# A change to a kernel

A Trainium2 kernel in raw Bass. Each change is traced through the code before it is run; then its result is given, and at the end why.

## The inputs

From the reference program:

~~~python
D_MODEL = 1024
BATCH = 1
SEQ = 1024
DEPTH = 2
GRID_W = 64
CTX_LEN = 256
CHUNK = 128
A_HEADS = 4
A_HEAD_DIM = 128
A_W = A_HEADS * A_HEAD_DIM
B_GROUPS = 4
B_GROUP_DIM = 128
B_W = B_GROUPS * B_GROUP_DIM
AB_IN = 3 * A_W + 2 * B_W
AB_OUT = A_W + B_W
C_HEADS = 16
C_KV_HEADS = 4
C_GROUP = C_HEADS // C_KV_HEADS
C_HEAD_DIM = 64
C_Q_W = C_HEADS * C_HEAD_DIM
C_KV_W = C_KV_HEADS * C_HEAD_DIM
C_IN = 2 * C_Q_W + 2 * C_KV_W
WINDOW = 128
Q_BLOCK = 128
ROPE_BASE = 10000.0
NORM_EPS = 1e-6
NEG_INF = -1e30
N_EVEN = (DEPTH + 1) // 2
N_ODD = DEPTH // 2
DEPTH_2 = 1
D_MIX = D_MODEL
ATTN_WIDTH = D_MIX // 2
HEAD_DIM = 64
N_HEADS = ATTN_WIDTH // HEAD_DIM
CONV_WIDTH = D_MIX - ATTN_WIDTH
CONV_GROUPS = CONV_WIDTH // HEAD_DIM
CONV_K = 31
D_IN = 3 * ATTN_WIDTH + N_HEADS + 2 * CONV_WIDTH
D_FF = int(math.ceil((8 * D_MODEL / 3) / 256) * 256)
N_MOD = 6
EPS = 1e-6
_drawn_inputs = setup_inputs
def setup_inputs(seed=0):
    out = dict(first_inputs(seed))
    for name, value in second_inputs(seed + 1).items():
        if name != "x":
            out[name + "_2"] = value
    return out
def setup_inputs(seed=0):
    import zlib
    import numpy as np
    out = dict(_drawn_inputs(seed))
    spreads = {}
    factors = {'ctx': 4.029,
     'norm_g': 7.674,
     'ada_b': 2.875,
     'v_norm_g': 8.0,
     'spatial_b': 8.0,
     'sink_logit': 8.0,
     'final_g': 2.745,
     'conv_b_2': 40.727,
     'conv_ln_g_2': 16.024,
     'conv_ln_b_2': 64.0,
     'mix_pre_g_2': 3.199,
     'mix_post_g_2': 10.475,
     'ffn_pre_g_2': 3.107,
     'ffn_post_g_2': 12.303,
     'ada_b_2': 3.614}
    for name, (base, spread) in spreads.items():
        noise = np.random.default_rng([zlib.crc32(name.encode()), seed]).standard_normal(out[name].shape)
        drawn = base * np.exp(spread * noise) if base else spread * noise
        out[name] = __import__('jax').numpy.asarray(drawn.astype(out[name].dtype))
    for name, factor in factors.items():
        out[name] = (out[name] * factor).astype(out[name].dtype)
    return out
~~~

## The kernel

This version passes the check below. Parts that the changes do not touch are left out, as marked.

~~~python
import math
from contextlib import ExitStack
import numpy as np
import concourse.bass as bass
from concourse import mybir
F32 = mybir.dt.float32
F32R = mybir.dt.float32r
ALU = mybir.AluOpType
ACT = mybir.ActivationFunctionType
AX = mybir.AxisListType
P = 128
D = 1024
KT = D // P
T = 1024
C = 256
HALF = 512
NB_T = T // P
EPS = 1e-6
NEG = -1e30
# ... lines 20 to 49 left out
def shape_tables():
# ... lines 51 to 55 left out
        both = np.concatenate([np.cos(ang) * s, -np.sin(ang) * s], axis=1)
# ... lines 57 to 60 left out
    both = np.concatenate([np.cos(ang) * s, -np.sin(ang) * s], axis=1)
# ... lines 62 to 71 left out
    left = np.where(m >= q, 0.0, -NEG)
# ... lines 73 to 81 left out
def plan():
# ... lines 83 to 87 left out
        tl.append(dict(kind=kind, name=name, layer=layer, group=group, part=part, ws=ws, kts=kts,
                       mid=mid, last=last, h=h, **kw))
# ... lines 90 to 92 left out
        tl.append(dict(kind=kind, name=name, **kw))
    def ada_beside(*vs):
        return [(v, k, x, slot("raw", ("ada", v, k, x), None)) for v in vs for k in range(KT) for x in range(2)]
    def adav(v, n, first=KT):
# ... lines 97 to 200 left out
    def ada_pool(v, half):
        tiles = [(v, k, x, slot("raw", ("ada", v, k, x), None)) for k in range(4 * half, 4 * half + 4) for x in range(2)]
# ... lines 203 to 319 left out
    def hidden(ch, p, w, last=True, **kw):
        lin(("fi", ch, p), "fi", ch, p, w, last=last, **kw)
    def hidden_out(ch, p, w, last=True, gs=(0, 1)):
# ... lines 323 to 340 left out
    def ada_half(half):
        tiles = [(11, k, x, slot("raw", ("ada", 11, k, x), None)) for k in range(4 * half, 4 * half + 4) for x in range(2)]
# ... lines 343 to 396 left out
def program(nc, a, marks, old):
    TL, SLOTS = plan()
    ctx = ExitStack()
    with ctx:
        slab = ctx.enter_context(nc.sbuf_tensor("slab", [P, 227328 // 4], F32))
        base = [None]
        def at(name, shape, dt, off):
            return nc.alloc_sbuf_tensor_at(name, [P] + shape, dt, offset=BASE + off)
        BASE = 1152
        HREG, WREG, XREG = 0, 81920, 122880
        MREG = 163840
        HXH, HXL = at("HXH", [KT, T], F32R, HREG), at("HXL", [KT, T], F32R, HREG + 32768)
        HCH, HCL = at("HCH", [KT, C], F32R, HREG + 65536), at("HCL", [KT, C], F32R, HREG + 73728)
# ... lines 410 to 435 left out
        IDF, IDR, ONF = small("IDF", [P]), small("IDR", [P], F32R), small("ONF", [P])
        MOD = small("MOD", [12, 2, KT])
        MX, SU, RC = ([small(f"{n}{b}", [4]) for b in range(2)] for n in ("MX", "SU", "RC"))
# ... lines 439 to 445 left out
        EX = o[0]
# ... lines 447 to 469 left out
        KS, VS = at("KS", [4, T + C], F32R, XREG), at("VS", [10, 4, P], F32R, XREG + 20480)
# ... lines 471 to 474 left out
        PB = [at(f"PB{b}", [4, 642], F32, HREG + 16384 + 10272 * b) for b in range(2)]
        PTH, PTL = at("PTH", [5, HALF], F32R, HREG + 36928), at("PTL", [5, HALF], F32R, HREG + 47168)
# ... lines 477 to 482 stand in the diff
        CSUM, CRST = at("CSUM", [T], F32, M), at("CRST", [T], F32, M + 4096)
        CSQ = [at(f"CSQ{b}", [T], F32, M + 8192 + 4096 * b) for b in range(2)]
# ... lines 485 to 510 left out
        PS = ctx.enter_context(nc.psum_tensor("PS", [P, 8, HALF], F32))
# ... lines 512 to 524 left out
        def did(semaphore, *names, by=1):
            counts[semaphore.name] = counts.get(semaphore.name, 0) + by
            for n in names:
                marks[n] = (semaphore, counts[semaphore.name])
        def so_far(semaphore):
            return counts[semaphore.name]
        def upto(*name):
            return of(*name)[1]
        def of(*name):
            name = name[0] if len(name) == 1 else name
            if not old:
                return products_done, 1
            s, v = old[name]
            return semaphores[s.name], v
# ... lines 539 to 542 left out
        products_done, scalar_done = sem("products_done"), sem("scalar_done")
        vector_done, gpsimd_done = sem("vector_done"), sem("gpsimd_done")
# ... lines 545 to 561 left out
        rq_loaded, g_loaded, ot_stored, nb_loaded = (
            [sem(f"{n}{b}") for b in range(2)]
            for n in ("rq_loaded", "g_loaded", "ot_stored", "nb_loaded"))
        HOME = {e["name"]: e["home"] for e in TL if e.get("home")}
# ... lines 566 to 625 left out
        PV_LAG, OTT_AT, OTA_AT = {"c": 3, "f": 2}, {"c": 11, "f": 13}, {"c": 13, "f": 14}
        PT_RING = {"c": 5, "f": 8}
        def spread(which):
            steps = 32 if which == "c" else 16
            tiles = {}
            for z in range(steps):
                n = tcount(z + 1, which) - tcount(z, which)
                for x, u in enumerate(AT[which][n]):
                    tiles.setdefault(4 * z + u, []).append((z, x))
# ... lines 635 to 640 stand in the diff
            return max(TB[which][z, x] for x in range(tile_count(z, which)))
        def weights_of(z, i4):
            return (PB2E, PB2O)[z % 2][z // 2 % 2][i4]
        def step_at(u, at, steps):
            z = (u - at) // 4
            return z if (u - at) % 4 == 0 and 0 <= z < steps else None
# ... lines 647 to 686 left out
        cur, only = 0, None
# ... lines 688 to 728 left out
        def bank(name, b, n=HALF, p0=0, p1=P):
# ... lines 730 to 754 left out
        def x_rows(part, tb, n=1):
# ... lines 756 to 773 left out
        CO_STARTS = (131, 132)
# ... lines 775 to 779 left out
        def store_out(queue, part, tb, x, g=slice(0, 2)):
# ... lines 781 to 786 left out
        def _(sp):
            with nc.allow_non_contiguous_dma(reason="small parameters"):
                sp.dma_start(IDF[:, :], a["t_ident"]).then_inc(rows_loaded, 16)
# ... lines 790 to 824 left out
            def load_q(b):
                kv, hf = b // 2, b % 2
                if b < 2:
                    for j in range(4):
                        sp.wait_ge(q_stored[j], upto("qst", ("q", 1, "h1"), j))
                if b == 1:
                    sp.wait_ge(products_done, upto("job", ("g", 1, "h1")))
                if b >= 2:
                    sp.wait_ge(products_done, upto("sc", "c", 16 * (b - 1) - 1))
                for x in range(2):
                    for half in range(2):
                        src = QXD[x][64 * half:64 * half + 64, 2 * kv:2 * kv + 2, hf * HALF:(hf + 1) * HALF]
                        for o_ in (slice(0, 64), slice(64, P)):
                            sp.dma_start(QS[b % 2][x][o_, half:4:2, :].bitcast(F32), src).then_inc(rq_loaded[b % 2], 16)
                            did(rq_loaded[b % 2], ("rql", b), by=16)
# ... lines 840 to 846 stand in the diff
                    sp.wait_ge(vector_done, upto("XW", 1))
                    sp.wait_ge(products_done, upto("job", ("g", 1, "h1")))
                sp.dma_start(GT[b % 2][:, :, :],
                             GD[:, 2 * kv:2 * kv + 2, hf * HALF:(hf + 1) * HALF]).then_inc(g_loaded[b % 2], 16)
                did(g_loaded[b % 2], ("gl", b), by=16)
            def load_qk(hd):
# ... lines 853 to 861 left out
                for dst, src in ((QH2, QHD), (QL2, QLD), (KS2, None)):
                    for o_, kd in ((slice(0, 64), KHD), (slice(64, P), KLD)):
                        sp.dma_start(dst[b][o_, :].bitcast(F32), (kd if src is None else src)[own_, p_, :]).then_inc(qk_loaded[b], 16)
                        did(qk_loaded[b], ("qkl", hd), by=16)
            def load_nb(hd):
                if hd >= 2:
                    sp.wait_ge(vector_done, upto("mx", "f", 4 * (2 * (hd - 2) + 1) + 3))
# ... lines 869 to 898 left out
            def load_rows(n):
                if n == 1:
                    sp.wait_ge(products_done, upto("sc", "c", 111))
                else:
                    sp.wait_ge(vector_done, upto("mx", "f", 55))
                for pair in range(4 if n == 1 else 2):
                    if n == 1:
                        sp.wait_ge(ot_stored[0], upto("ost", "c", 2 * pair))
                    elif pair == 0:
                        sp.wait_ge(ot_stored[0], upto("ost", "f", 0))
                        sp.wait_ge(ot_stored[1], upto("ost", "f", 1))
                    else:
                        sp.wait_ge(ot_stored[0], upto("ost", "f", 2))
                        sp.wait_ge(ot_stored[1], upto("ost", "f", 3, 0))
# ... lines 913 to 934 stand in the diff
                if f == 8:
                    store_v()
# ... lines 937 to 944 left out
                    load_rows(2)
# ... lines 946 to 1010 left out
        def _(pool):
            g = nc.gpsimd
            def split(n):
                r, m = RPOS[n], HALF
                pool.wait_ge(raw_loaded[r], upto("raw", n))
                if SLOTS[n][1][:2] == ("b2", "f"):
# ... lines 1017 to 1019 left out
                    g.tensor_tensor(WFL[:, :], RAW[:, r, 0:8 * KT], WFH[:, :].bitcast(F32), ALU.subtract).then_inc(gpsimd_done, 1)
# ... lines 1021 to 1042 left out
                g.tensor_tensor(WL[:, sw, 0:m], raw_of(n)[:, 0:m], WH[:, sw, 0:m].bitcast(F32), ALU.subtract).then_inc(gpsimd_done, 1)
# ... lines 1044 to 1060 left out
            def ada_tile(v, k, x, n):
                acc, cond = ada_acc(v, None, x)[:, :], CS[:, k, 2:3] if v >= 6 else CS[:, k, 0:1]
                pool.wait_ge(raw_loaded[RPOS[n]], upto("raw", n))
                if k == 0:
                    g.tensor_scalar(acc, raw_of(n), cond, 0.0, ALU.mult, ALU.add).then_inc(gpsimd_done, 1)
                else:
                    pool.wait_ge(gpsimd_done, so_far(gpsimd_done))
                    tmp = ATMP[1 if v < 8 else 0 if v < 11 else 2][:, :]
                    g.tensor_scalar(tmp, raw_of(n), cond, 0.0, ALU.mult, ALU.add).then_inc(gpsimd_done, 1)
                    did(gpsimd_done, ("ada_product", v, k, x))
                    pool.wait_ge(gpsimd_done, upto("ada_product", v, k, x))
                    g.tensor_tensor(acc, tmp, acc, ALU.add).then_inc(gpsimd_done, 1)
                did(gpsimd_done, ("ada_acc", v, None, k, x), ("rawfree", n))
            def page_weights(e):
# ... lines 1075 to 1083 left out
                def low(pg, i):
# ... lines 1085 to 1088 left out
                    g.tensor_tensor(WL[:, unit_slot(u), :], src, WH[:, unit_slot(u), :].bitcast(F32), ALU.subtract).then_inc(gpsimd_done, 1)
# ... lines 1090 to 1115 left out
            for e in TL:
# ... lines 1117 to 1146 left out
                ahead = [x["ws"][-1] for x in TL[:TL.index(e)] if x.get("ws")]
# ... lines 1148 to 1153 left out
                left = list(e["ada"])
                if left:
                    done[0] = left[-1][-1] + 1
                if e["kind"] == "attc":
                    pool.wait_ge(products_done, upto("job", ("adac", 5, 1)))
                    pool.wait_ge(vector_done, upto("kr", ("q", 1, "h1"), 3))
                    pool.wait_ge(products_done, upto("job", ("g", 1, "h1")))
# ... lines 1161 to 1176 stand in the diff
                            n = (4 * (s % 2) + i4 + 1) * P
                            pool.wait_ge(vector_done, upto("rc", "f", 4 * s + i4))
                            x = weights_of(s, i4)[:, :]
                            g.tensor_scalar(x, x, RC[s % 2][:, i4:i4 + 1], 1.0, ALU.mult, ALU.mult).then_inc(gpsimd_done, 1)
                            did(gpsimd_done, ("P", "f", s, i4))
                            if left and i4 in (0, 3):
                                ada_tile(*left.pop(0))
            split_until(len(SLOTS))
        @block.tensor
        def _(pe):
            mm = nc.tensor.matmul
            def three(out, wh, wl, xh, xl, first, last, group=True):
                kw = {} if group else {"skip_group_check": True}
                mm(out, wh, xh, start=first, stop=False, **kw)
                mm(out, wh, xl, start=False, stop=False, **kw)
                return mm(out, wl, xh, start=False, stop=last, **kw)
            def stat(name, n, part):
# ... lines 1194 to 1198 left out
                mm(bank(name, 0, w), ONF[:, :], sum_of(n, part)[:, 0:w], start=True, stop=True).then_inc(products_done, 1)
                did(products_done, ("job", name))
                if n == 2:
# ... lines 1202 to 1204 left out
                    mm(bank(name, 1, w), EPSM[:, :], SUM2[part][:, 0:w], start=False, stop=True).then_inc(products_done, 1)
# ... lines 1206 to 1315 left out
            for e in TL:
# ... lines 1317 to 1477 left out
                elif kind == "dft":
                    for x, r in enumerate((e["odd"], e["odd"] + 2)):
                        for q in range(2):
                            for i in range(2):
# ... lines 1482 to 1485 left out
                                for cs in range(2):
                                    w_ = slice(cs * 256, cs * 256 + 256)
# ... lines 1488 to 1495 left out
                elif kind == "dftc":
                    pe.wait_ge(vector_done, upto("AB", 9))
                    hc = [x[:, :, :].rearrange("p k c -> p (k c)") for x in (HCH, HCL)]
                    for kt in range(2):
                        n = e["ws"][kt]
                        pe.wait_ge(gpsimd_done, upto("w", n))
                        for cs in range(2):
                            w_ = slice(cs * 256, cs * 256 + 256)
# ... lines 1504 to 1518 left out
                elif kind == "yrows":
                    ch, half = e["ch"], e["half"]
                    off = PARTS[part][0] + half * 256
                    for k in range(KT):
                        pe.wait_ge(vector_done, upto("yadd", ch - 1, k // 4, part))
                        for t2 in range(2):
                            mm(bank(name, 2 * t2 + k // 4)[:, (k % 4) * P:(k % 4 + 1) * P],
                               Y[:, k, off + t2 * P:off + (t2 + 1) * P], IDF[:, :], is_transpose=True, start=k % 4 == 0, stop=False, skip_group_check=True)
                    for t2 in range(2):
# ... lines 1528 to 1536 left out
                        did(products_done, ("rows", part, 2 * half + t2), ("job", name),
                            *[("used", n) for w_ in e["wout"] for n in w_ if half + t2 == 2])
                elif kind == "attc":
# ... lines 1540 to 1545 stand in the diff
                            pe.wait_ge(*of("free", prev[name][1]))
                        if s < 32:
                            kv, i = s // 8, s % 8
# ... lines 1549 to 1554 stand in the diff
                            p0 = 1 if i in (0, 7) else 0
                            b0 = i - 1 if i > 0 else 0
                            nblk = 3 - p0
                            A_ = PS[:, sb, (1 + p0) * P:HALF]
                            kx = KS[:, kv, b0 * P:(b0 + nblk) * P]
                            mm(A_, qh, kx, start=True, stop=False, skip_group_check=True)
                            mm(A_, ql, kx, start=False, stop=True, skip_group_check=True)
                            B_ = PS[:, sb + 1, 0:256]
                            mm(B_, qh, KS[:, kv, T:T + C], start=True, stop=False)
                            ins = mm(B_, ql, KS[:, kv, T:T + C], start=False, stop=True)
                            hd = kv * 4 + h
                            if i == 0 or (h < 2 and i in (1, 7)):
                                sink = (PS[:, sb, p0 * P + 127:p0 * P + 128] if h < 2 else PS[:, sb + 1, 256:257])
# ... lines 1568 to 1591 stand in the diff
                            did(products_done, ("tr", "c", tb))
# ... lines 1593 to 1600 stand in the diff
                    for u in range(max(tiles) + PV_LAG["f"] + 1):
                        s, i4 = u // 4, u % 4
                        if u == 6:
                            conv_sums(("cvar", "x"), 2)
                        if u == min(tiles) + PV_LAG["f"]:
                            pe.wait_ge(*of("free", prev[name][1]))
                        if s < 16:
# ... lines 1608 to 1613 left out
                            else:
                                pe.wait_ge(vector_done, upto("mx", "f", u - 2))
                            pe.wait_ge(qk_loaded[hd % 2], upto("qkl", hd))
                            q = slice(i * P, (i + 1) * P)
                            for b in range(G + 1):
                                w_ = min(n - b * HALF, HALF)
# ... lines 1620 to 1628 left out
                        for z, j in tiles.get(u - PV_LAG["f"], []):
                            tb, hd, G = TB["f"][z, j], z // 2, z % 2
                            c0 = max(0, j - 4 * G) * P
                            last = j == 4 * G + 3
# ... lines 1633 to 1636 left out
                            pe.wait_ge(vector_done, upto("ptl", "f", tb))
                            mm(PS[:, 6 + z % 2, c0:HALF], VS2[hd % 2][:, j, :], PT2H[:, tb % PT_RING["f"], c0:HALF],
                               start=j == 0, stop=False, skip_group_check=True)
                            mm(PS[:, 6 + z % 2, c0:HALF], VS2[hd % 2][:, j, :], PT2L[:, tb % PT_RING["f"], c0:HALF],
                               start=False, stop=last, skip_group_check=True).then_inc(products_done, 1)
                            did(products_done, ("pvt", "f", tb), *([("pv", "f", z)] if last else []))
                        for z, j in tiles.get(u, []):
                            tb = TB["f"][z, j]
                            if tb >= 2:
                                pe.wait_ge(vector_done, upto("ptl", "f", tb - 2))
# ... lines 1647 to 1652 left out
                        if u in WO_STARTS:
                            if u == 71:
                                pe.wait_ge(vector_done, upto("mx", "f", 63))
                            lin_step(next(x for x in TL if x["name"] == ("wo", 0, "h0")), *WO_STARTS[u])
        @block.scalar
        def _(act):
            A = nc.scalar.activation
            stg, outn = [0], []
            def high_q(name, j):
                act.wait_ge(vector_done, upto("kr", name, j))
                at_ = QLINS.index(name)
# ... lines 1664 to 1672 left out
                act.dma_start(QXD[x][:, group * 4 + j, off:off + w], SQ[x][j][:, :].bitcast(F32)).then_inc(q_stored[j], 16)
                did(q_stored[j], ("qst", name, j), by=16)
# ... lines 1675 to 1680 stand in the diff
                did(scalar_done, ("pth", "c", tb))
            def weights_high2(z, j):
                tb, c0 = TB["f"][z, j], max(0, j - 4 * (z % 2)) * P
                act.wait_ge(products_done, upto("tr", "f", tb))
                if tb >= PT_RING["f"]:
                    act.wait_ge(products_done, upto("pvt", "f", tb - PT_RING["f"]))
                A(PT2H[:, tb % PT_RING["f"], c0:HALF], PS[:, 4 + tb % 2, c0:HALF], ACT.Copy).then_inc(scalar_done, 1)
                did(scalar_done, ("pth", "f", tb))
            def pv_act(z):
                act.wait_ge(products_done, upto("pv", "c", z))
                if z:
                    act.wait_ge(vector_done, upto("ota", z - 1))
# ... lines 1693 to 1712 left out
            def conv_square(j):
                act.wait_ge(vector_done, upto("cc", j))
                if j >= 2:
                    act.wait_ge(vector_done, upto("csqr", 1))
# ... lines 1717 to 1723 stand in the diff
                did(ot_stored[b % 2], ("ost", "c", b), by=16)
            def store_low(name):
# ... lines 1726 to 1732 left out
            def split_home(group, off, j, lo):
                if group == "v2":
                    return VSD[off + j * P:off + (j + 1) * P, :, lo, :]
                return {"q2": (QHD, QLD), "k2": (KHD, KLD)}[group][lo][:, j, off:off + HALF]
# ... lines 1737 to 1749 left out
            for e in TL:
# ... lines 1751 to 1754 left out
                if kind == "params":
# ... lines 1756 to 1773 left out
                    A(IDR[:, :], IDF[:, :], ACT.Copy).then_inc(scalar_done, 1)
# ... lines 1775 to 1798 left out
                elif kind == "sum":
                    n = e["n"]
                    w = PARTS[part][1]
                    for i, k in enumerate(e.get("ks", range(KT))):
# ... lines 1803 to 1813 left out
                        first = name in HOME and k == 0
                        A(sum_of(n, part)[:, 0:w] if first else tm(name, i, w), src, ACT.Square).then_inc(scalar_done, 1)
# ... lines 1816 to 2146 left out
                elif kind in ("abfetch", "abload"):
# ... lines 2148 to 2165 left out
                    hh = HXH[:, n, :] if n < 8 else HCH[:, 4 * (n - 8):4 * (n - 7), :].rearrange("p k c -> p (k c)")
# ... lines 2167 to 2286 left out
                elif kind == "attc":
                    tiles = spread("c")
                    for u in range(4 * 31 + OTT_AT["c"] + 1):
# ... lines 2290 to 2297 left out
                        if s < 32:
                            i = s % 8
                            lo = (128 if i in (0, 7) else 0) + h // 2
                            x = PB[s % 2][:, h, lo:641 + h // 2]
                            act.wait_ge(vector_done, upto("mx", "c", u))
                            A(x, x, ACT.Exp, scale=-1.0, bias=MX[s % 2][:, h:h + 1],
                              accum_out=SU[s % 2][:, h:h + 1]).then_inc(scalar_done, 1)
# ... lines 2305 to 2310 left out
                elif kind == "attf":
                    tiles = spread("f")
                    for u in range(4 * 15 + OTT_AT["f"] + 1):
# ... lines 2314 to 2323 left out
                        if s < 16:
                            n = (4 * (s % 2) + i4 + 1) * P
                            x = weights_of(s, i4)[:, :]
                            act.wait_ge(vector_done, upto("mx", "f", u))
                            A(x, x, ACT.Exp, scale=-1.0, bias=MX[s % 2][:, i4:i4 + 1],
                              accum_out=SU[s % 2][:, i4:i4 + 1]).then_inc(scalar_done, 1)
# ... lines 2330 to 2355 left out
        def _(dve):
            v = nc.vector
            def rope(name, j, off, w, dst=None):
# ... lines 2359 to 2371 left out
                v.tensor_tensor(x if dst is None else dst, x, y, ALU.add).then_inc(vector_done, 1)
                did(vector_done, ("kr", name, j), ("tm", (name, 2 * j + 1)), *([("tm", (name, 2 * j))] if dst is not None else []))
            def low_q(name, j):
                dve.wait_ge(scalar_done, upto("sq", name, j, 0))
                v.tensor_tensor(SQ[1][j][:, :], RX[j][:, :], SQ[0][j][:, :].bitcast(F32), ALU.subtract).then_inc(vector_done, 1)
                did(vector_done, ("sq", name, j, 1))
            def pv_dve(z):
# ... lines 2379 to 2383 left out
                o_ = OT[b % 2][:, :, i * P:(i + 1) * P]
                v.tensor_tensor(o_[0:64], src[0:64, 0, :, :], OTT[0:64, :, :], ALU.add).then_inc(vector_done, 1)
# ... lines 2386 to 2393 stand in the diff
                    dve.wait_ge(g_loaded[b % 2], upto("gl", b))
                    v.tensor_tensor(OT[b % 2][:, :, :], OT[b % 2][:, :, :], GT[b % 2][:, :, :], ALU.mult).then_inc(vector_done, 1)
                    did(vector_done, ("og", b))
# ... lines 2397 to 2411 left out
            def low_rows(n, part, ks):
                b = 0 if part == "h0" else 1
                for k in ks:
                    if part == "h0" and n == 1:
                        dve.wait_ge(gpsimd_done, upto("ada_acc", 10, None, KT - 1, 1))
                        if k == 1:
                            dve.wait_ge(products_done, upto("pvt", "c", TB["c"][31, 1]))
                        if k > 1:
                            dve.wait_ge(products_done, upto("pv", "c", 31))
                    if part == "h0" and n == 2:
                        if k >= 4:
                            dve.wait_ge(products_done, upto("tr", "f", TB["f"][15, {7: 4, 6: 6, 5: 7, 4: 7}[k]]))
# ... lines 2424 to 2426 left out
                    v.tensor_tensor(hs(part, k, 1), rows_of(n, part, k), hs(part, k, 0).bitcast(F32), ALU.subtract).then_inc(vector_done, 1)
# ... lines 2428 to 2430 left out
            for e in TL:
# ... lines 2432 to 2450 left out
                elif kind == "small":
                    dve.wait_ge(scalar_done, upto("swh"))
                    dve.wait_ge(scalar_done, upto("smallh"))
                    v.tensor_tensor(SWL[:, :, :].rearrange("p h q -> p (h q)"), bank(name, 0),
                                        SWH[:, :, :].rearrange("p h q -> p (h q)").bitcast(F32), ALU.subtract).then_inc(vector_done, 1)
                    did(vector_done, ("free", name))
                    v.tensor_tensor(CHL[:, :], CHRAW[:, :], CHH[:, :].bitcast(F32), ALU.subtract).then_inc(vector_done, 1)
                    did(vector_done, "small_split")
                elif kind == "adav":
                    vv, n = e["v"], e["n"]
                    for k in e["ks"]:
                        for x in range(2):
                            w_ = e["ws"][k]
                            dve.wait_ge(raw_loaded[RPOS[w_]], upto("raw", w_))
# ... lines 2465 to 2533 left out
                elif kind in ("stat", "statpost"):
# ... lines 2535 to 2538 left out
                    v.reciprocal(rstd_of(n, part, w), r_[:, 0:w]).then_inc(vector_done, 1)
                    did(vector_done, ("rstd", n, part))
                    dve.wait_ge(vector_done, so_far(vector_done))
                elif kind == "apply":
# ... lines 2543 to 2552 left out
                    def lo(i):
                        k = ks[i]
                        dve.wait_ge(scalar_done, upto("hi", n, part, k))
                        v.scalar_tensor_tensor(hs(part, k, 1), tm(name, i, w), shift(n, part, k), hs(part, k, 0).bitcast(F32),
                                               ALU.add, ALU.subtract).then_inc(vector_done, 1)
# ... lines 2558 to 2568 left out
                elif kind == "xw":
                    dve.wait_ge(scalar_done, upto("sq1", 2, part))
                    v.reciprocal(R1[part][:, :], R1[part][:, :]).then_inc(vector_done, 1)
# ... lines 2572 to 2579 left out
                elif kind in ("lin", "tok", "kv"):
# ... lines 2581 to 2584 left out
                    elif layer == "ab" and group == "xb" and part == "h1":
# ... lines 2586 to 2591 left out
                        v.tensor_tensor(x0, x0, x1, ALU.subtract).then_inc(vector_done, 1)
# ... lines 2593 to 2761 left out
                elif kind == "abload":
                    n = e["a"]
                    hl = HXL[:, n, :] if n < 8 else HCL[:, 4 * (n - 8):4 * (n - 7), :].rearrange("p k c -> p (k c)")
                    hh = HXH[:, n, :] if n < 8 else HCH[:, 4 * (n - 8):4 * (n - 7), :].rearrange("p k c -> p (k c)")
# ... lines 2766 to 2833 left out
                elif kind == "pages":
# ... lines 2835 to 2845 left out
                    def hidden_low(pg, p):
# ... lines 2847 to 2850 left out
                        v.tensor_tensor(AHL[:, x, c0:c0 + HALF], tm(name, t), AHH[:, x, c0:c0 + HALF].bitcast(F32),
                                        ALU.subtract).then_inc(vector_done, 1)
# ... lines 2853 to 2900 left out
                elif kind == "yrows":
                    for t2 in range(2):
# ... lines 2903 to 2915 left out
                        v.reciprocal(r, r).then_inc(vector_done, 1)
# ... lines 2917 to 2986 left out
                elif kind == "flog":
                    FA, FB, FC = (x[0:8, :] for x in FL)
                    dve.wait_ge(scalar_done, upto("fln"))
                    v.tensor_tensor(FC, FC, FB, ALU.subtract).then_inc(vector_done, 1)
# ... lines 2991 to 2996 left out
                elif kind == "cmean":
                    dve.wait_ge(scalar_done, upto("cmu"))
                    for j in range(4):
                        v.tensor_tensor(CA[:, j, :], CA[:, j, :], CRST[:, :], ALU.subtract).then_inc(vector_done, 1)
# ... lines 3001 to 3012 left out
                elif kind == "attc":
                    dve.wait_ge(masks_loaded, upto("masksm"))
                    tiles = spread("c")
# ... lines 3016 to 3025 stand in the diff
                            low(z, ti)
                        z = step_at(u, OTA_AT["c"], 32)
                        if z is not None:
                            pv_dve(z)
                        if s < 32:
                            i = s % 8
                            lo, x = (128 if i in (0, 7) else 0), h // 2
                            mask = {0: MK0, 7: MK7}.get(i, MKM)
                            src = PS[:, 2 * (u % 2):2 * (u % 2) + 2, :].rearrange("p b n -> p (b n)")[:, 127 + lo + x:768 + x]
                            dve.wait_ge(products_done, upto("sc", "c", u))
                            if s >= 2:
                                dve.wait_ge(products_done, upto("tr", "c", last_tile(s - 2, "c")))
                            v.tensor_tensor_reduce(out=PB[s % 2][:, h, lo + x:641 + x], in0=src, in1=mask[:, x:641 - lo + x],
# ... lines 3039 to 3051 stand in the diff
                            low_rows(1, "h0", CO_LOW[u])
                elif kind == "attf":
                    tiles = spread("f")
                    def low2(z, j):
                        tb, c0 = TB["f"][z, j], max(0, j - 4 * (z % 2)) * P
                        w_ = tb % PT_RING["f"]
# ... lines 3058 to 3061 left out
                        dve.wait_ge(scalar_done, upto("pth", "f", tb))
                        v.tensor_tensor(PT2L[:, w_, c0:HALF], PS[:, 4 + tb % 2, c0:HALF],
                                        PT2H[:, w_, c0:HALF].bitcast(F32), ALU.subtract).then_inc(vector_done, 1)
                        did(vector_done, ("ptl", "f", tb))
                    for u in range(4 * 15 + OTA_AT["f"] + 1):
# ... lines 3067 to 3081 left out
                        if 1 <= u <= 64:
                            y, b, hh = u - 1, (u - 1) // 4 % 2, (u - 1) % 4
                            dve.wait_ge(scalar_done, upto("exp", "f", y))
                            if y >= 8:
                                dve.wait_ge(gpsimd_done, upto("P", "f", y // 4 - 2, hh))
                            v.reciprocal(RC[b][:, hh:hh + 1], SU[b][:, hh:hh + 1]).then_inc(vector_done, 1)
# ... lines 3088 to 3097 left out
                        if u in CONV_TAIL[0:4]:
                            x = CRST[:, CONV_TAIL.index(u) * 256:(CONV_TAIL.index(u) + 1) * 256]
                            v.reciprocal(x, x).then_inc(vector_done, 1)
# ... lines 3101 to 3128 left out
~~~

## The check

Each version is built for the chip and then run in the instruction-level simulator with its race detector on. The run must end, and the outputs must be finite and agree with the reference within bounds. A version can fail by a data race, a semaphore race, a deadlock, NaN or inf, wrong values, a read of memory that it has not written, or a refusal by the build. The simulator fills memory that was never written with NaN and refuses most reads of bytes that still belong to an earlier tile.

## Change 1, to the kernel above

~~~diff
--- before.py
+++ after.py
@@ -477,6 +477,8 @@
         OT = [at(f"OT{b}", [2, HALF], F32, M + 8192 + 4096 * b) for b in range(2)]
         GT = [at(f"GT{b}", [2, HALF], F32, M + 16384 + 4096 * b) for b in range(2)]
         OTT = at("OTT", [2, P], F32, M + 24576)
+        PTF = [at(f"PTF{b}", [HALF], F32, EX + 4096 + 2048 * b) for b in range(4)]
+        RCB = [at(f"RCB{b}", [4, 64], F32, EX + 12288 + 1024 * b) for b in range(2)]
         MKM, MK0, MK7 = at("MKM", [642], F32, M + 25600), at("MK0", [514], F32, M + 28192), at("MK7", [514], F32, M + 30272)
         SINK = at("SINK", [16], F32, M + 32352)
         U = at("U", [4, T + TAPS - 1], F32, M)
@@ -635,6 +637,23 @@
             return tiles
         TILES = {w: [x for u, xs in sorted(spread(w).items()) for x in xs] for w in "cf"}
         TB = {w: {x: n for n, x in enumerate(TILES[w])} for w in "cf"}
+        POOL_C = ()
+        C_LAG = {x: 4 if x[1] in POOL_C else PV_LAG["c"] for x in TILES["c"]}
+        SPREAD_C, PRODUCTS_C = spread("c"), {}
+        for u0, xs_ in sorted(SPREAD_C.items()):
+            for x in xs_:
+                PRODUCTS_C.setdefault(u0 + C_LAG[x], []).append(x)
+        FIRST_C, LAST_C = {}, {}
+        for u0 in sorted(PRODUCTS_C):
+            for x in PRODUCTS_C[u0]:
+                FIRST_C.setdefault(x[0], x)
+                LAST_C[x[0]] = x
+        ADA_AT = [u0 for u0 in range(4, 124) if u0 % 4 == 0 or (u0 % 4 == 3 and u0 // 4 % 5 < 3)][:48]
+        GATE_AT = 15
+        SCALES = {}
+        for z in range(32):
+            for r in range(2):
+                SCALES[{30: 128, 31: 130}.get(z, 4 * z + 10) + r] = (z, r)
         def tile_count(z, which):
             return tcount(z + 1, which) - tcount(z, which)
         def last_tile(z, which):
@@ -840,7 +859,7 @@
             def load_g(b):
                 kv, hf = b // 2, b % 2
                 if b >= 2:
-                    sp.wait_ge(vector_done, upto("og", b - 2))
+                    sp.wait_ge(*of("og", b - 2))
                 else:
                     for j in range(3):
                         sp.wait_ge(*of("tm", (("g", 1, "h1"), 1 + j)))
@@ -913,22 +932,27 @@
                     sp.dma_start(LR[0][:, 2 * pair:2 * pair + 2, :],
                                  OD[:, 2 * pair:2 * pair + 2, 0:HALF]).then_inc(rows_back[pair], 16)
                     did(rows_back[pair], ("lr", n, "h0", pair), by=16)
+            ATT_LOADS = {}
+            for b in range(2, 8):
+                c = next((x for x in range(4, 48) if ADA_AT[x - 4] >= 16 * b - 14), 48)
+                ATT_LOADS.setdefault(c, []).append(b)
             def beside(n):
                 c, f = n - first_ada(8), n - first_wo
                 if n == RSLOTS:
                     load_small()
                 if c == -8:
                     load_q(0)
-                if 0 <= c <= 48 and c % 8 == 0:
-                    if c // 8 < 6:
-                        load_g(c // 8)
-                    else:
-                        load_q(7)
-                        load_g(6)
-                        load_g(7)
-                        load_rows(1)
-                if 0 <= c < 48 and c % 8 == 4:
-                    load_q(c // 8 + 1)
+                if c == 0:
+                    load_g(0)
+                    load_g(1)
+                if c == 4:
+                    load_q(1)
+                for b in range(2, 8):
+                    if c in ATT_LOADS and b in ATT_LOADS[c]:
+                        load_g(b)
+                        load_q(b)
+                if c == 48:
+                    load_rows(1)
                 if f == 0:
                     load_qk(0)
                     load_nb(0)
@@ -1161,16 +1185,42 @@
                 else:
                     pool.wait_ge(cum_stored, upto("cumst"))
                 if e["kind"] == "attc":
-                    for s in range(32):
-                        i = s % 8
-                        lo = 129 if i in (0, 7) else 1
-                        for h in range(4):
-                            pool.wait_ge(vector_done, upto("rc", "c", 4 * s + h))
-                            x = PB[s % 2][:, h, lo:641]
-                            g.tensor_scalar(x, x, RC[s % 2][:, h:h + 1], 1.0, ALU.mult, ALU.mult).then_inc(gpsimd_done, 1)
-                            did(gpsimd_done, ("P", "c", s, h))
-                            if left and s + h and h in (3, 0):
-                                ada_tile(*left.pop(0))
+                    def split_tile(z, ti):
+                        tb = TB["c"][z, ti]
+                        w_ = tb % PT_RING["c"]
+                        pool.wait_ge(scalar_done, upto("ptf", z, ti))
+                        if tb >= PT_RING["c"]:
+                            pool.wait_ge(products_done, upto("pvt", "c", tb - PT_RING["c"]))
+                        g.tensor_scalar(PTH[:, w_, :], PTF[z % 4][:, :], 1.0, 0.0, ALU.mult, ALU.add).then_inc(gpsimd_done, 1)
+                        did(gpsimd_done, ("pth", "c", tb))
+                        pool.wait_ge(gpsimd_done, upto("pth", "c", tb))
+                        g.tensor_tensor(PTL[:, w_, :], PTF[z % 4][:, :], PTH[:, w_, :].bitcast(F32), ALU.subtract).then_inc(gpsimd_done, 1)
+                        did(gpsimd_done, ("ptl", "c", tb), ("ptf_free", z))
+                    def spread_reciprocals(z):
+                        pool.wait_ge(vector_done, upto("rc", "c", z))
+                        if z >= 2:
+                            pool.wait_ge(products_done, upto("rb", z - 2, 1))
+                        g.tensor_scalar(RCB[z % 2][:, :, :], RC[z % 2][:, :].unsqueeze(2).broadcast_to([P, 4, 64]), 1.0, 1.0,
+                                        ALU.mult, ALU.mult).then_inc(gpsimd_done, 1)
+                        did(gpsimd_done, ("rcb", z))
+                    for u in range(4 * 31 + 9):
+                        z = step_at(u, 5, 32)
+                        if z is not None:
+                            spread_reciprocals(z)
+                        for z, ti in SPREAD_C.get(u - 1, []):
+                            if ti in POOL_C:
+                                split_tile(z, ti)
+                        z = step_at(u, GATE_AT, 32)
+                        if z is not None and z % 4 == 3:
+                            b = z // 4
+                            pool.wait_ge(vector_done, upto("ota", z))
+                            pool.wait_ge(vector_done, upto("gr", z, 1))
+                            g.tensor_tensor(OT[b % 2][:, :, :], OT[b % 2][:, :, :], GT[b % 2][:, :, :], ALU.mult).then_inc(gpsimd_done, 1)
+                            did(gpsimd_done, ("og", b))
+                        if u in ADA_AT:
+                            if u >= 8:
+                                pool.wait_ge(vector_done, upto("mx", "c", u - 4))
+                            ada_tile(*left[ADA_AT.index(u)])
                 else:
                     for s in range(16):
                         for i4 in range(4):
@@ -1540,6 +1590,14 @@
                     pe.wait_ge(*of("free", prev[name][0]))
                     pe.wait_ge(vector_done, upto("nsk"))
                     tiles = spread("c")
+                    def turn_reciprocals(z, r):
+                        if z >= 30:
+                            pe.wait_ge(vector_done, upto("gr", z - 1, r))
+                        pe.wait_ge(gpsimd_done, upto("rcb", z))
+                        nc.tensor.transpose(PS[:, 2 * r + 1, 384:HALF],
+                                            RCB[z % 2][:, 2 * r:2 * r + 2, :].rearrange("p h d -> p (h d)"),
+                                            IDF[:, :]).then_inc(products_done, 1)
+                        did(products_done, ("rb", z, r))
                     for u in range(max(tiles) + PV_LAG["c"] + 1):
                         s, h = u // 4, u % 4
                         if u == min(tiles):
@@ -1549,6 +1607,10 @@
                             sb = 2 * (u % 2)
                             if u >= 2:
                                 pe.wait_ge(vector_done, upto("mx", "c", u - 2))
+                            if u in SCALES:
+                                turn_reciprocals(*SCALES[u])
+                            if u - 2 in SCALES:
+                                pe.wait_ge(vector_done, upto("gr", *SCALES[u - 2]))
                             pe.wait_ge(rq_loaded[(s // 4) % 2], upto("rql", s // 4))
                             q = slice((i % 4) * P, (i % 4 + 1) * P)
                             qh, ql = (QS[(s // 4) % 2][x][:, h, q] for x in range(2))
@@ -1568,24 +1630,27 @@
                                 ins = mm(sink, ONF[0:1, :], NSK[0:1, hd:hd + 1], start=True, stop=True)
                             ins.then_inc(products_done, 1)
                             did(products_done, ("sc", "c", u))
-                        for z, ti in tiles.get(u - PV_LAG["c"], []):
+                        if 128 <= u < 132:
+                            pe.wait_ge(vector_done, upto("mx", "c", 126 + u % 2))
+                            turn_reciprocals(*SCALES[u])
+                        for z, ti in PRODUCTS_C.get(u, []):
                             tb, p_ = TB["c"][z, ti], key_blocks(z)[ti]
                             kv, i = z // 8, z % 8
                             blk = 8 + p_ - 3 if p_ >= 3 else (p_ - 1 if i == 0 else 5 + p_ if i == 7 else i - 1 + p_)
-                            last = ti == tile_count(z, "c") - 1
-                            if ti == 0 and z >= 2:
+                            first, last = FIRST_C[z] == (z, ti), LAST_C[z] == (z, ti)
+                            if first and z >= 2:
                                 pe.wait_ge(vector_done, upto("pvfree", "c", z - 2))
-                            pe.wait_ge(vector_done, upto("ptl", "c", tb))
-                            mm(PS[:, 6 + z % 2, :], VS[:, blk, kv, :], PTH[:, tb % PT_RING["c"], :], start=ti == 0, stop=False)
+                            pe.wait_ge(*of("ptl", "c", tb))
+                            mm(PS[:, 6 + z % 2, :], VS[:, blk, kv, :], PTH[:, tb % PT_RING["c"], :], start=first, stop=False)
                             mm(PS[:, 6 + z % 2, :], VS[:, blk, kv, :], PTL[:, tb % PT_RING["c"], :], start=False,
                                stop=last).then_inc(products_done, 1)
                             did(products_done, ("pvt", "c", tb), *([("pv", "c", z)] if last else []))
                         for z, ti in tiles.get(u, []):
                             tb, p_ = TB["c"][z, ti], key_blocks(z)[ti]
                             if tb >= 2:
-                                pe.wait_ge(vector_done, upto("ptl", "c", tb - 2))
+                                pe.wait_ge(*of("turned", "c", tb - 2))
                             for hh in range(4):
-                                pe.wait_ge(gpsimd_done, upto("P", "c", z, hh))
+                                pe.wait_ge(scalar_done, upto("exp", "c", 4 * z + hh))
                                 ins = nc.tensor.transpose(PS[:, 4 + tb % 2, hh * P:(hh + 1) * P],
                                                           PB[z % 2][:, hh, 1 + p_ * P:1 + (p_ + 1) * P], IDF[:, :])
                             ins.then_inc(products_done, 1)
@@ -1593,8 +1658,10 @@
                         if u in CO_STARTS:
                             if u == CO_STARTS[0]:
                                 pe.wait_ge(vector_done, upto("mx", "c", 127))
+                            else:
+                                pe.wait_ge(vector_done, upto("gr", 31, 1))
                             lin_step(next(x for x in TL if x["name"] == ("co", 0, "h0")), 0,
-                                     (0, 1) if u == CO_STARTS[0] else (2, 3))
+                                     (0, 2) if u == CO_STARTS[0] else (1, 3))
                 elif kind == "attf":
                     pe.wait_ge(scalar_done, upto("masks2"))
                     tiles = spread("f")
@@ -1675,6 +1742,12 @@
             def weights_high(z, ti):
                 tb = TB["c"][z, ti]
                 act.wait_ge(products_done, upto("tr", "c", tb))
+                if ti in POOL_C:
+                    if z >= 4:
+                        act.wait_ge(gpsimd_done, upto("ptf_free", z - 4))
+                    A(PTF[z % 4][:, :], PS[:, 4 + tb % 2, :], ACT.Copy).then_inc(scalar_done, 1)
+                    did(scalar_done, ("ptf", z, ti), ("turned", "c", tb))
+                    return
                 if tb >= PT_RING["c"]:
                     act.wait_ge(products_done, upto("pvt", "c", tb - PT_RING["c"]))
                 A(PTH[:, tb % PT_RING["c"], :], PS[:, 4 + tb % 2, :], ACT.Copy).then_inc(scalar_done, 1)
@@ -1717,7 +1790,7 @@
                 A(CSQ[j % 2][:, :], CA[:, j, :], ACT.Square).then_inc(scalar_done, 1)
                 did(scalar_done, ("csq", j))
             def store_o(act, b):
-                act.wait_ge(vector_done, upto("og", b))
+                act.wait_ge(*of("og", b))
                 kv, hf = b // 2, b % 2
                 act.dma_start(OD[:, 2 * kv:2 * kv + 2, hf * HALF:(hf + 1) * HALF],
                               OT[b % 2][:, :, :]).then_inc(ot_stored[b % 2], 16)
@@ -2386,8 +2459,6 @@
                 did(vector_done, ("ota", z))
                 v.tensor_tensor(o_[64:P], src[64:P, 1, :, :], OTT[64:P, :, :], ALU.add).then_inc(vector_done, 1)
                 did(vector_done, ("ota", z), ("pvfree", "c", z), ("free", "attc"))
-                if i == 3 and b < 7:
-                    gated(b)
             def gated(b):
                 if True:
                     dve.wait_ge(vector_done, so_far(vector_done))
@@ -3016,10 +3087,12 @@
                     def low(z, ti):
                         tb = TB["c"][z, ti]
                         w_ = tb % PT_RING["c"]
+                        if ti in POOL_C:
+                            return
                         dve.wait_ge(scalar_done, upto("pth", "c", tb))
                         v.tensor_tensor(PTL[:, w_, :], PS[:, 4 + tb % 2, :], PTH[:, w_, :].bitcast(F32),
                                         ALU.subtract).then_inc(vector_done, 1)
-                        did(vector_done, ("ptl", "c", tb))
+                        did(vector_done, ("ptl", "c", tb), ("turned", "c", tb))
                     for u in range(4 * 31 + OTA_AT["c"] + 1):
                         s, h = u // 4, u % 4
                         for z, ti in tiles.get(u - 1, [])[:1]:
@@ -3039,13 +3112,21 @@
                                                    scale=1.0, scalar=3e38, op0=ALU.add, op1=ALU.min,
                                                    accum_out=MX[s % 2][:, h:h + 1]).then_inc(vector_done, 1)
                             did(vector_done, ("mx", "c", u))
-                        if 1 <= u <= 128:
-                            y, b, hh = u - 1, (u - 1) // 4 % 2, (u - 1) % 4
-                            dve.wait_ge(scalar_done, upto("exp", "c", y))
-                            if y >= 8:
-                                dve.wait_ge(gpsimd_done, upto("P", "c", y // 4 - 2, hh))
-                            v.reciprocal(RC[b][:, hh:hh + 1], SU[b][:, hh:hh + 1]).then_inc(vector_done, 1)
-                            did(vector_done, ("rc", "c", y))
+                        z = step_at(u, 5, 32)
+                        if z is not None:
+                            dve.wait_ge(scalar_done, upto("exp", "c", 4 * z + 3))
+                            if z >= 2:
+                                dve.wait_ge(gpsimd_done, upto("rcb", z - 2))
+                            v.reciprocal(RC[z % 2][:, :], SU[z % 2][:, :]).then_inc(vector_done, 1)
+                            did(vector_done, ("rc", "c", z))
+                        if u in SCALES:
+                            z, r = SCALES[u]
+                            b = z // 4
+                            dve.wait_ge(products_done, upto("rb", z, r))
+                            dve.wait_ge(g_loaded[b % 2], upto("gl", b))
+                            x = GT[b % 2][:, r, z % 4 * P:(z % 4 + 1) * P]
+                            v.tensor_tensor(x, PS[:, 2 * r + 1, 384:HALF], x, ALU.mult).then_inc(vector_done, 1)
+                            did(vector_done, ("gr", z, r))
                         for z, ti in tiles.get(u - 1, [])[1:]:
                             low(z, ti)
                         if u in CO_LOW:
~~~

### Trace

1. The hunks in order:
   - PTF (4 x 2048 bytes at EX+4096) and RCB (2 x 1024 bytes at EX+12288).
   - Tables: POOL_C empty, C_LAG, PRODUCTS_C, ADA_AT, SCALES.
   - load_g waits through `of("og", b - 2)`; loads of Q and G move to new `c` values.
   - Pool: scaling of PB goes; RCB broadcasts and the gate product come in.
   - PE: transposes of RCB into banks 1 and 3, columns 384:512; first/last flags from FIRST_C and LAST_C; transposes of PB wait for exp; co starts with banks (0,2), then (1,3).
   - ACT: weights_high branch, store_o wait.
   - DVE: gated(b<7) removed, `low` branch, one reciprocal of 4 columns per z, GT scaled from PSUM.

2. POOL_C is `()`. So split_tile and the PTF branches never run, C_LAG is 3 everywhere, and PRODUCTS_C[u] equals tiles[u-3] in the same order. FIRST_C is the earliest-issued tile. "turned" and "ptl" are the same DVE count, so the bank-4/5 reuse wait is as strong as before. PTF is never read.

3. Does unscaled P reach the transposes complete? PE waits `upto("exp","c",4*z+hh)` for all four heads. Exp covers lo..641+h//2, including columns 1+p_*128 for every used block. DVE rewrites PB[s%2] only after `tr` of last_tile(s-2), which follows all four exps. No reader of the removed "P","c" marks is printed. Closed by that wait.

4. RC/SU/RCB. Step z: DVE at u=4z+5 waits exp 4z+3, and rcb z-2 if z>=2. Pool waits rc z, and rb (z-2,1) if z>=2, then writes RCB[z%2]. PE waits rcb z. SU[z%2] is next written by exp at 4z+8, which waits mx 4z+8, later in DVE order than rc z. MX[z%2] is rewritten at 4z+8, after the exp wait at 4z+5. First trip: exp 3, rc 0 at 5, rcb 0, rb (0,0) at PE u=10. Last: rc 31 at u=129, Pool's range(133) reaches 129, rb (31,0) at 130. Ordered.

5. PSUM banks. The Trainium skill's PSUM page says two engines on the same bank and quadrant collide even at different columns. r=0 falls on even u (bank 1), r=1 on odd u (bank 3), the same pair as the scores of u.
   - At u=10 PE has waited mx 8, so DVE has left banks 0,1. DVE reads gr only after its own mx 10, which waited sc 10, so PE's scores in bank 1 are done.
   - PE next touches bank 1 at u=12, after mx 10 and `gr` of SCALES[10]. The same holds at u=11/13.
   - Could a turn at u precede the gr of u-2? SCALES has u mod 4 in {2,3} below 128, so no.
   - Tail: u=128 waits mx 126 and gr (29,0); u=129 waits mx 127 and gr (29,1); u=130 waits gr (30,0); u=131 waits gr (30,1). co at 131 takes 0,2 while gr (31,0) may read 1; co at 132 takes 1,3 after gr (31,1).
   Each crossing has a wait.

6. Does start=True of the scores hurt the transposed block? The Trainium skill says first_mm clears bits, not data; the transposed columns are never accumulated onto. DVE's mx reads up to column 256 of the second bank, never 384. Harmless.

7. Layout. RCB[:, 2r:2r+2, :] flattened is (head 2r, 64), (head 2r+1, 64). Transposed: partitions 0:64 hold head 2r and 64:128 head 2r+1, columns the 128 queries. load_q places half 0/1 of tile 2kv+pair at head half+2*pair, so GT[:, r] has exactly those heads. Column block z%4 with b=z//4 matches hf. RCB is F32, IDF is F32. One PSUM and one SBUF input on DVE is legal; the Pool ops touch SBUF only. Exp is at most about 1 and SU includes the row maximum, so 1/SU is finite. The algebra P*(1/S)*V*G = (PV)*(G/S) holds.

8. Gate product. Pool waits ota z (second mark, so both halves) and gr (z,1), which follows gr (z,0) on DVE's in-order queue. It writes OT[b%2]; store_o waits og. load_g(b) waits og b-2, so GT is not overwritten early. b=7 would be u=139, outside Pool's range; `gated` stays for it, and the removed call had excluded b=7, so its caller is among left-out lines. DVE there waits its own so_far, after gr 31. OT's reuse wait is in left-out 2379 to 2383.

9. Deadlock by SP blocking on og? ADA_AT is 4,7,8,11,12,16,20,23,24,27,28,31,32,36,40,43,... and counts 30+18=48.
   - b=2: first entry >=18 is index 6, c=10. og 0 is at Pool u=27, before that trip's tile; it needs tiles 0..8, and 0..9 are issued.
   - b=3: index 13, c=17; og 1 at 43 needs up to 14.
   - b=4: index 19, c=23; og 2 at 59 needs up to 21.
   - b=5: index 25 (67), c=29; og 3 at 75 needs up to 28 (72). Tight, but 0..28 precede 29.
   - b=6: index 31 (83), c=35; og 4 at 91 needs up to 34.
   - b=7: index 38 (100), c=42; og 5 at 107 needs up to 40.
   - c=48: og 6 at 123 needs up to 46.
   Q(b) is needed by PE at u=16b; og b-2 needs DVE only to 16b-7, below that. No cycle.

10. Does ACT's store_o now close a cycle? og b on Pool sits behind rcb z+2 (DVE u=4z+13, exp 4z+11). The old og at DVE u=4z+13 also followed exp 4z+11. The store's place in the ACT loop is left out; the printed dependence gains only mx 4z+13 and its PE score. No cycle is shown.

11. load_g(1) moves from c=8 to c=0. Its else branch holds the same tm, XW 1 and g-job waits as for b=0. load_q(b) still waits sc 16(b-1)-1, the last reader of QS[b%2].

12. EX+14336: the value of EX and any neighbours there rest on left-out lines, so no sum can be formed and no overlap is shown. The broadcast input of RC is a zero-step read, ordinary for a source.

13. Weighing: no printed fault. The riskiest new access is DVE's read of banks 1/3 beside PE's scores, closed by the gr wait at u-2 and by z>=30. Remaining doubt lies in EX space and ACT's store position. The forecast is that the version should pass.

Verdict before the run: it passes the check (chance of passing: 77 in 100).

### Result

The version passed the check.

## Why change 1 passed

A near version failed with a data race:

~~~text
PsumBankConflict: PSUM bank conflict (core 0): PE WRITE(PS) and the earlier DVE READ(PS) both use PSUM bank 3, partitions 0-31, and nothing orders them: the earlier instruction is DVE instruction #1139 and engine PE is only synchronized with DVE instructions through #1138.
Prior Instruction I-26472 : DVE TensorTensor wait:S[g_loaded1]>=64 out=[dt.float32@GT1_179_set+640:[[1024, 128], [1, 128]]] in=[dt.float32@PS_set+1920:[[4096, 128], [1, 128]], dt.float32@GT1_179_set+640:[[1024, 128], [1, 128]]] op=AluOpType.mult  update:S[vector_done]++1
[cut]
~~~

From that version to this one:

~~~diff
--- before.py
+++ after.py
@@ -1592,8 +1592,6 @@
                     tiles = spread("c")
                     def turn_reciprocals(z, r):
-                        if (z, r) == (31, 0):
-                            pe.wait_ge(vector_done, upto("gr", 30, 0))
-                        if (z, r) == (31, 1):
-                            pe.wait_ge(vector_done, upto("gr", 30, 1))
+                        if z >= 30:
+                            pe.wait_ge(vector_done, upto("gr", z - 1, r))
                         pe.wait_ge(gpsimd_done, upto("rcb", z))
                         nc.tensor.transpose(PS[:, 2 * r + 1, 384:HALF],
~~~

The weak point is the tail. `SCALES` puts `(29, 0)`, `(29, 1)` at u=126, 127 and `(30, 0)`, `(30, 1)`, `(31, 0)`, `(31, 1)` at 128 to 131. The line `pe.wait_ge(vector_done, upto("gr", *SCALES[u - 2]))` stands under `if s < 32`, so it ends at u=127. The tail's `upto("mx", "c", 126 + u % 2)` covers only the score read. In DVE's loop the `gr` multiply follows that `mx`, so one more count is needed.

`if z >= 30` with `upto("gr", z - 1, r)` supplies it. The near version waited only for z=31. Its turn `(30, 1)` at u=129 waited for `mx` 127, and nothing made it wait for `gr` (29, 1). The message agrees: `PS_set+1920` is 3*512+384, `GT1_179_set+640` is r=1, z%4=1, `g_loaded1>=64` is b=7, hence z=29. PE was synchronized through #1138 and the read is #1139; #1138 is then likely `mx` 127, and the PE write is likely turn `(30, 1)`.

The deciding rule is the Trainium skill's PSUM page: two engines may not access one bank and quadrant together, whatever the columns, and the message enforces it. Before u=128 the `u - 2` wait and the alternate banks give the order; `co` on banks 1 and 3 waits for `gr` (31, 1). The chip was not run.

The trace in hindsight. The forecast was right. Step 5 decided it: it ran u=128 to 131, found `gr` (29, 0), (29, 1), (30, 0), (30, 1) awaited in turn, and step 13 named `z>=30`. No step that the verdict rests on is false, but step 10 leaves out that on Pool's in-order queue `og` follows the `ada_tile` calls of earlier trips, each with its own `raw_loaded` wait, which step 9 weighs. Recounting gives 30+18=48 entries in `ADA_AT`, loads at c=10, 17, 23, 29, 35, 42, and Pool's range ending at u=132, as stated. Steps 8, 10 and 12 left the caller of `gated`, the place of `store_o` and the neighbours of EX to left-out lines, and step 9 assumed what is issued at each `c`. The pass settles these for the simulator: no hang, race or overlap was reported.

To carry over. When a second engine starts reading spare columns of a PSUM bank that PE reuses, check in the loop's tail, past the guard of the main wait, that each PE write waits for that reader's own last count, since the count of the earlier read in the same trip falls short.
